# A change to a kernel

A Trainium2 kernel in raw Bass. Each change is traced through the code before it is run; then its result is given, and at the end why.

## The inputs

From the reference program:

~~~python
D_MODEL = 1024
BATCH = 1
SEQ = 1024
DEPTH = 1
DEC_BATCH = 1
DEC_SEQ = 32
PAST_LEN = 256
CHUNK = 64
HEAD_DIM = 64
H_A = 8
KV_A = 2
GROUP_A = H_A // KV_A
WINDOW = 128
WIN_CHUNKS = WINDOW // CHUNK
BAND = (WIN_CHUNKS + 1) * CHUNK
H_B = 8
SB_BLOCK = 128
N_BUCKETS = 32
MAX_DIST = 128
D_FF = ((8 * D_MODEL + 3 * 256 - 1) // (3 * 256)) * 256
W_QA = H_A * HEAD_DIM
W_KVA = KV_A * HEAD_DIM
W_B = H_B * HEAD_DIM
PROJ_SIZES = (W_QA, W_KVA, W_KVA, W_B, W_B, W_B, D_MODEL, D_MODEL)
PROJ_WIDTH = sum(PROJ_SIZES)
SCALE = 1.0 / math.sqrt(HEAD_DIM)
EPS = 1e-6
NEG = -1e30
kernel_name = 'hybrid_swa_sink_stickbreak_streaming_step'
_drawn_inputs = setup_inputs
def setup_inputs(seed: int = 0) -> dict:
    key = jax.random.key(seed)
    ks = jax.random.split(key, 20)
    f32 = jnp.float32
    nrm = lambda k, shape, s: jax.random.normal(k, shape, f32) * s
    gain = lambda k: 1.0 + nrm(k, (DEPTH, D_MODEL), 0.05)
    return {
        'x_prompt': nrm(ks[0], (BATCH, SEQ, D_MODEL), 1.0),
        'x_sample': nrm(ks[1], (DEC_BATCH, DEC_SEQ, D_MODEL), 1.0),
        'cache_swa_k': nrm(ks[2], (DEPTH, DEC_BATCH, WINDOW, KV_A, HEAD_DIM), 1.0),
        'cache_swa_v': nrm(ks[3], (DEPTH, DEC_BATCH, WINDOW, KV_A, HEAD_DIM), 1.0),
        'cache_sb_k': nrm(ks[4], (DEPTH, DEC_BATCH, PAST_LEN, H_B, HEAD_DIM), 1.0),
        'cache_sb_v': nrm(ks[5], (DEPTH, DEC_BATCH, PAST_LEN, H_B, HEAD_DIM), 1.0),
        'rel_bias': nrm(ks[6], (N_BUCKETS, H_A), 0.3),
        'attn_sink': nrm(ks[7], (DEPTH, H_A), 0.5),
        'norm_mix_pre': gain(ks[8]),
        'norm_mix_post': gain(ks[9]),
        'norm_ffn_pre': gain(ks[10]),
        'norm_ffn_post': gain(ks[11]),
        'w_in': nrm(ks[12], (DEPTH, D_MODEL, PROJ_WIDTH), D_MODEL ** -0.5),
        'w_branch_a': nrm(ks[13], (DEPTH, W_QA, D_MODEL), W_QA ** -0.5),
        'w_branch_b': nrm(ks[14], (DEPTH, W_B, D_MODEL), W_B ** -0.5),
        'w_out': nrm(ks[15], (DEPTH, D_MODEL, D_MODEL), D_MODEL ** -0.5),
        'w_gate_up': nrm(ks[16], (DEPTH, D_MODEL, 2 * D_FF), D_MODEL ** -0.5),
        'w_down': nrm(ks[17], (DEPTH, D_FF, D_MODEL), D_FF ** -0.5),
    }
def setup_inputs(seed=0):
    import zlib
    import numpy as np
    out = dict(_drawn_inputs(seed))
    spreads = {}
    factors = {'attn_sink': 64.0}
    for name, (base, spread) in spreads.items():
        noise = np.random.default_rng([zlib.crc32(name.encode()), seed]).standard_normal(out[name].shape)
        drawn = base * np.exp(spread * noise) if base else spread * noise
        out[name] = __import__('jax').numpy.asarray(drawn.astype(out[name].dtype))
    for name, factor in factors.items():
        out[name] = (out[name] * factor).astype(out[name].dtype)
    return out
~~~

## The kernel

This version passes the check below. Parts that the changes do not touch are left out, as marked.

~~~python
from contextlib import ExitStack
import math
import numpy as np
import concourse.bass as bass
from concourse import mybir
ACT = mybir.ActivationFunctionType
ALU = mybir.AluOpType
AX = mybir.AxisListType
F32 = mybir.dt.float32
F32R = mybir.dt.float32r
P = 128
D = 1024
SEQ = 1024
DEC = 32
PAST = 256
WINDOW = 128
CHUNK = 64
HD = 64
H_A, KV_A, H_B = 8, 2, 8
N_BUCKETS, MAX_DIST = 32, 128
D_FF = ((8 * D + 3 * 256 - 1) // (3 * 256)) * 256
# ... lines 22 to 27 stand in the diff
KT = D // P
NBLK = SEQ // P
NT = NBLK + 1
ROWS = [P] * NBLK + [DEC]
REL = 384
HALF = 512
FT = D_FF // P
# ... lines 35 to 37 left out
COL_KB, COL_VB = COL_QB + H_B * HD, COL_QB + 2 * H_B * HD
COL_GATE = COL_QB + 3 * H_B * HD
CREDIT = 2
def past(count):
    return count + CREDIT
def chunk(c):
    return slice(c * CW, (c + 1) * CW)
def toks(t):
    return slice(t * P, t * P + ROWS[t])
def token_rows(prompt, sample, t):
    return prompt[0, toks(t), :] if t < NBLK else sample[0, :, :]
def build(nc, x_prompt, x_sample, cache_swa_k, cache_swa_v, cache_sb_k, cache_sb_v, rel_bias, attn_sink,
# ... lines 50 to 56 left out
    def sem(name):
        return outer.enter_context(nc.semaphore(name))
    def sb(ctx, name, shape, dt=F32):
        return ctx.enter_context(nc.sbuf_tensor(name, shape, dt))
    def bank(ctx, name):
        return ctx.enter_context(nc.psum_tensor(name, [P, 512], F32))
    with ExitStack() as outer:
# ... lines 64 to 69 stand in the diff
            w_raw = sb(same, "w_raw", [P, 2, 3, KT, P])
        w_hi = sb(outer, "w_hi", [P, 3, KT, P], F32R)
        w_lo = sb(outer, "w_lo", [P, 3, KT, P], F32R)
        NX = 3
        with ExitStack() as same:
            xtok = sb(same, "xtok", [P, NX, D])
# ... lines 76 to 81 left out
        o_scope = outer.enter_context(ExitStack())
        ot = sb(o_scope, "ot", [P, KT, TOKENS])
        with ExitStack() as ctx:
# ... lines 85 to 87 left out
            wt = sb(ctx, "a_wt", [P, 2, 4, P])
# ... lines 89 to 94 left out
            NU = 7
# ... lines 96 to 98 left out
            qs = sb(ctx, "a_qs", [P, 4, TOKENS], F32R)
# ... lines 100 to 110 left out
            tb = [bank(ctx, f"a_tb{n}") for n in range(2)]
            ob = bank(ctx, "a_ob")
            tp = (*zb, *tb)
# ... lines 114 to 118 left out
            zeroed = sem("zeroed")
            ident_ready = sem("ident_ready")
# ... lines 121 to 138 left out
            stack_hi = sem("a_stack_hi")
# ... lines 140 to 142 left out
            kc_hi = sem("a_kc_hi")
            turned = sem("a_turned")
            tok_out = sem("a_tok_out")
            wt_out = sem("a_wt_out")
# ... lines 147 to 154 left out
            w_ready = sem("a_w_ready")
            o_done = sem("a_o_done")
            o_out = sem("a_o_out")
            gate_out = sem("a_gate_out")
            gate_stored = [sem(f"a_gate_stored{n}") for n in range(2)]
            kv_stored = sem("a_kv_stored")
            passed = sem("a_passed")
            NSTEP = 2 * NT
# ... lines 163 to 166 left out
            AHEAD, BETWEEN, FILL = 12, 8, (17, 6, 3)
            FILLED = AHEAD + 3 * BETWEEN
# ... lines 169 to 174 left out
            def _(sp):
                for mine in (kv_stored,):
                    sp.sem_inc(mine, CREDIT)
                def load(j, at):
                    sp.dma_start(w_raw[:, 1, SLOT[j], :, :], W[:, :, bass.ds(at, P)]).then_inc(raw_loaded[SLOT[j]], 16)
                for t, r in enumerate(ROWS):
# ... lines 181 to 196 left out
                with sp.Fori(0, KV_A) as g:
                    k_at, v_at, c_at = (sp.snap(g * HD + col) for col in (COL_KA, COL_VA, 0))
                    gate_at = [sp.snap(g * (4 * P) + (COL_GATE + j * P)) for j in range(NU - NPROJ)]
                    next_at = sp.snap(g * (COL_QB - 4 * HD) + 4 * HD)
                    sp.wait_ge(gemm_done, past(g * CH))
                    sp.sem_inc(passed, 1)
                    load(1, sp.snap(g * (4 * HD) + 2 * HD))
                    for half, at in enumerate((k_at, v_at)):
                        sp.dma_start(w_raw[:, 1, SLOT[2], :, half * HD:(half + 1) * HD], W[:, :, bass.ds(at, HD)]
                                     ).then_inc(raw_loaded[SLOT[2]], 16)
                    sp.wait_ge(o_done, past(g * NSTEP))
                    sp.sem_inc(passed, 1)
# ... lines 209 to 212 left out
                    for j in range(3):
                        sp.wait_ge(gemm_done, past(g * CH + (j + 1) * NCH))
                        sp.sem_inc(passed, 1)
                        load(3 + j, gate_at[j])
                    sp.wait_ge(tok_out, past(g * 4 + 3))
                    for dst, f in ((swa_k_prompt, 0), (swa_v_prompt, HD)):
                        sp.dma_start(dst[0, 0].rearrange("t h d -> t (h d)")[:, bass.ds(c_at, HD)],
                                     kv[:, NBLK - 1, f:f + HD]).then_inc(kv_stored, 16)
                    for dst, f in ((swa_k_sample, 0), (swa_v_sample, HD)):
                        sp.dma_start(dst[0, 0].rearrange("t h d -> t (h d)")[:, bass.ds(c_at, HD)],
                                     kv[0:DEC, NBLK, f:f + HD]).then_inc(kv_stored, 16)
                    sp.wait_ge(gemm_done, past(g * CH + 4 * NCH))
                    sp.sem_inc(passed, 1)
                    load(0, next_at)
                    sp.wait_ge(gemm_done, past(g * CH + 5 * NCH))
                    sp.sem_inc(passed, 1)
                    load(6, gate_at[3])
                sp.wait_ge(kv_stored, past(64 * KV_A))
                for n in range(2):
                    sp.wait_ge(gate_stored[n], past(16 * (GATES // 2) * KV_A))
            @block.gpsimd
            def _(pool):
                for mine in (lo_done,):
                    pool.sem_inc(mine, CREDIT)
                def lo(g, j):
                    pool.wait_ge(hi_done, past(g * NU + (j + 1)))
                    pool.tensor_tensor(w_lo[:, SLOT[j % NU], :, :], w_raw[:, 1, SLOT[j % NU], :, :], w_hi[:, SLOT[j % NU], :, :].bitcast(F32),
                                       ALU.subtract).then_inc(lo_done, 1)
                pool.memset(ident[:, :], 0.0).then_inc(zeroed, 1)
                pool.memset(epst[:, :], EPS).then_inc(ident_ready, 1)
# ... lines 243 to 248 stand in the diff
                pool.tensor_copy(bias[:, :, :], bass.AP(tensor=back.tensor, offset=back.offset + 2 * P - 1,
                                                        ap=[list(back.ap[0]), [2 * P, H_A], [-1, 2 * P]])).then_inc(bias_turned, 1)
                with pool.Fori(0, KV_A) as g:
                    for j in range(1, NU + 1):
                        lo(g, j)
            @block.scalar
            def _(act):
                for mine in (hi_done, stack_hi, kc_hi, wt_out, exps, o_out, gate_out, *gate_stored):
                    act.sem_inc(mine, CREDIT)
                def hi(g, j):
                    so_far, each = {0: (16, 0), 1: (16, 48), 2: (32, 48), 3: (32, 32), 4: (32, 48), 5: (48, 48), 6: (48, 48),
                                    7: (48, 32)}[j]
                    act.wait_ge(raw_loaded[SLOT[j % NU]], g * each + so_far)
                    act.activation(w_hi[:, SLOT[j % NU], :, :], w_raw[:, 1, SLOT[j % NU], :, :],
                                   ACT.Copy).then_inc(hi_done, 1)
                def gate_chunk(g, r):
                    c = r % NCH
                    act.wait_ge(gemm_done, past(g * CH + NPROJ * NCH + r + 1))
                    act.wait_ge(gate_stored[r % 2], past(g * (16 * (GATES // 2)) + 16 * (r // 2)))
                    act.activation(gst[:, r % 2, :], gm[c][:, 0:CW], ACT.Copy).then_inc(gate_out, 1)
                    act.wait_ge(gate_out, past(g * GATES + (r + 1)))
                    act.dma_start(gate_dram[bass.ds(g * 4 + r // NCH, 1), :, chunk(c)].rearrange("o p t -> (o p) t"),
                                  gst[:, r % 2, :]).then_inc(gate_stored[r % 2], 16)
                act.wait_ge(ident_ready, 1)
                act.activation(warm[:, :], epst[:, :], ACT.Sqrt)
                for t in range(NT + 1):
                    if t == 3:
                        hi(0, 0)
                    if t < NT:
                        r = ROWS[t]
# ... lines 279 to 284 left out
                        act.activation(stat[0:r, t, 1:2], stat[0:r, t, 0:1], ACT.Sqrt, bias=epst[0:r, 0:1],
                                       scale=1.0 / D).then_inc(rooted, 1)
                    if t >= 1:
                        for half in range(2):
                            n = 2 * (t - 1) + half
                            r = ROWS[t - 1]
                            act.wait_ge(h_turned, n + 1)
                            act.activation(x_hi[:, 4 * half:4 * half + 4, toks(t - 1)],
                                           tp[n % 4][:, :].rearrange("p (k t) -> p k t", t=P)[:, :, 0:r],
                                           ACT.Copy).then_inc(hi_ready, 1)
                with act.Fori(0, KV_A) as g:
                    hi(g, 1)
                    hi(g, 2)
                    for j in range(NPROJ):
                        for c in range(NCH):
                            act.wait_ge(gemm_done, past(g * CH + (NCH * j + c + 1)))
                            for a in range(2):
                                if j < 2:
                                    dst, src = qs[0:HD, 2 * j + a, chunk(c)], gm[c][a * HD:(a + 1) * HD, 0:CW]
                                else:
                                    dst, src = kh[a * HD:(a + 1) * HD, chunk(c)], gm[c][0:HD, 0:CW]
                                act.activation(dst, src, ACT.Copy).then_inc(stack_hi, 1)
                        hi(g, 3 + j)
                    act.wait_ge(turned, past(g * TURN + 4))
                    act.activation(kch[:, :], tb[1][:, 0:P], ACT.Copy).then_inc(kc_hi, 1)
                    sent = 0
                    for i in range(NT + 1):
# ... lines 312 to 316 left out
                        if i >= 1:
                            for t in range(2):
                                s, q = 2 * (i - 1) + t, ROWS[i - 1]
                                act.wait_ge(turned, past(g * TURN + (4 + s + 1)))
                                act.wait_ge(o_done, past(g * NSTEP + max(s - 1, 0)))
                                src = tb[s % 2][:, :].rearrange("p (n t) -> p n t", t=P)
# ... lines 323 to 328 left out
                                last.then_inc(wt_out, 1)
                            for t in range(2):
                                s, q = 2 * (i - 1) + t, ROWS[i - 1]
                                act.wait_ge(o_done, past(g * NSTEP + (s + 1)))
                                act.activation(ot[:, bass.ds(g * 2 + t, 1), toks(i - 1)].rearrange("p o t -> p (o t)"),
                                               ob[:, 0:q], ACT.Copy).then_inc(o_out, 1)
                        if i < NT:
                            for t in range(2):
                                s, q, b = 2 * i + t, ROWS[i], (2 * i + t) % NB
                                act.wait_ge(turned, past(g * TURN + (4 + s - NB + 1 if s >= NB else 0)))
                                act.wait_ge(neg_max, past(g * NSTEP + (s + 1)))
# ... lines 340 to 347 left out
            def _(pe):
# ... lines 349 to 459 left out
            def _(dve):
# ... lines 461 to 463 left out
                for t in range(NT + 1):
# ... lines 465 to 473 left out
                    if t >= 1:
                        for half in range(2):
# ... lines 476 to 478 left out
                            ks = slice(4 * half, 4 * half + 4)
                            dve.tensor_tensor(x_lo[:, ks, toks(t - 1)],
                                              tp[n % 4][:, :].rearrange("p (k t) -> p k t", t=P)[:, :, 0:r],
                                              x_hi[:, ks, toks(t - 1)].bitcast(F32), ALU.subtract).then_inc(lo_ready, 1)
# ... lines 483 to 491 left out
                with dve.Fori(0, KV_A) as g:
                    for j in range(NPROJ):
                        for c in range(NCH):
                            dve.wait_ge(stack_hi, past(g * ST + 2 * (NCH * j + c + 1)))
                            if j == 2:
                                dve.tensor_copy(kvt[:, chunk(c)], gm[c][:, 0:CW]).then_inc(kvt_ready, 1)
                            for a in range(2):
                                if j < 2:
                                    dve.tensor_tensor(qs[HD:P, 2 * j + a, chunk(c)], gm[c][a * HD:(a + 1) * HD, 0:CW],
                                                      qs[0:HD, 2 * j + a, chunk(c)].bitcast(F32), ALU.subtract).then_inc(stack_lo, 1)
# ... lines 502 to 505 left out
                    for n, blocks in enumerate((range(4), range(4, 8), range(8, 9))):
                        dve.wait_ge(turned, past(g * TURN + (n + 1)))
                        r, m = ROWS[blocks[0]], len(blocks)
                        dve.tensor_copy(kv[0:r, blocks[0]:blocks[0] + m, :],
                                        tb[n % 2][0:r, 0:m * P].rearrange("p (m f) -> p m f", f=P)).then_inc(tok_out, 1)
                    dve.wait_ge(kc_hi, past(g + 1))
                    dve.tensor_tensor(kcl[:, :], tb[1][:, 0:P], kch[:, :].bitcast(F32), ALU.subtract).then_inc(tok_out, 1)
                    dve.wait_ge(bias_ready, 2)
                    for i in range(NT):
                        q = ROWS[i]
                        for t in range(2):
                            s, b = 2 * i + t, (2 * i + t) % NB
                            heads = bass.ds(g * 4 + 2 * t, 2)
                            dve.wait_ge(z_done, past(g * NSTEP + (s + 1)))
                            dve.wait_ge(exps, past(g * (3 * NSTEP) + 3 * max(s - NB + 1, 0)))
                            z = zb[s % 2][0:q, :].rearrange("p (a k) -> p a k", a=2)[:, :, cols(i)]
                            dve.scalar_tensor_tensor(lg[0:q, b, :, cols(i)], z, SCALE, bias[0:q, heads, cols(i)],
                                                     ALU.mult, ALU.add).then_inc(z_out, 1)
                            dve.wait_ge(z_out, past(g * NSTEP + (s + 1)))
                            dve.tensor_reduce(st[0:q, b, 0, :], lg[0:q, b, :, cols(i)], AX.X, ALU.max).then_inc(row_max, 1)
                            dve.wait_ge(row_max, past(g * NSTEP + (s + 1)))
                            dve.scalar_tensor_tensor(st[0:q, b, 1, :], st[0:q, b, 0, :], -1.0, nsink[0:q, heads],
                                                     ALU.mult, ALU.min).then_inc(neg_max, 1)
                            dve.wait_ge(neg_max, past(g * NSTEP + (s + 1)))
                            dve.tensor_tensor(st[0:q, b, 2, :], st[0:q, b, 1, :], sink[0:q, heads], ALU.add).then_inc(sink_arg, 1)
                        for t in range(2):
                            s, b = 2 * i + t, (2 * i + t) % NB
                            dve.wait_ge(exps, past(g * (3 * NSTEP) + 3 * (s + 1)))
                            dve.tensor_tensor(st[0:q, b, 5, :], st[0:q, b, 3, :], st[0:q, b, 4, :], ALU.add).then_inc(den, 1)
                            dve.wait_ge(den, past(g * NSTEP + (s + 1)))
                            dve.reciprocal(st[0:q, b, 6, :], st[0:q, b, 5, :]).then_inc(inv, 1)
                            dve.wait_ge(inv, past(g * NSTEP + (s + 1)))
                            for a in range(2):
                                dve.tensor_scalar(pr[0:q, b, a, cols(i)], pr[0:q, b, a, cols(i)], st[0:q, b, 6, a:a + 1],
                                                  None, ALU.mult).then_inc(w_ready, 1)
        a_units_split = (lo_done, past(KV_A * NU + 1))
        a_multiplied = (gemm_done, past(KV_A * CH))
        a_gates_out = (gate_out, past(KV_A * GATES))
        a_logits_read = (z_out, past(KV_A * NSTEP))
        a_probs_out = (wt_out, past(KV_A * NSTEP))
        a_out = (o_out, past(KV_A * NSTEP))
        a_stored = ((kv_stored, past(64 * KV_A)), *((g, past(16 * (GATES // 2) * KV_A)) for g in gate_stored))
        m_raw = [w_raw[:, part, 2, :, :] for part in range(2)]
        m_raw_loaded = [sem(f"m_raw_loaded{n}") for n in range(2)]
        def load_branches(sp, it, j):
            for b, w in enumerate((w_branch_a, w_branch_b)):
                sp.dma_start(m_raw[j][:, b * (KT // 2):(b + 1) * (KT // 2), :], w[0].rearrange("(k p) n -> p k n", p=P)
                             [:, :, bass.ds(it * (2 * P) + j * P, P)]).then_inc(m_raw_loaded[j], 16)
        with ExitStack() as ctx:
            NU = 5
            NPROJ = 3
            SLOT = (0, 1, 2, 0, 1)
            qs = sb(ctx, "b_qs", [P, 2, TOKENS], F32R)
            kh = sb(ctx, "b_kh", [P, 2, TOKENS], F32R)
            kl = sb(ctx, "b_kl", [P, 2, TOKENS], F32R)
            kvt = sb(ctx, "b_kvt", [P, TOKENS])
            ktok = sb(ctx, "b_ktok", [P, NT, P])
            vtok = sb(ctx, "b_vtok", [P, NT, P])
            CB = PAST // P
            kc = sb(ctx, "b_kc", [P, 2, CB, P])
# ... lines 566 to 572 stand in the diff
            gst = sb(ctx, "b_gst", [P, 2, CW])
            gm = [bank(ctx, f"b_gm{n}") for n in range(NCH)]
            zb = [bank(ctx, f"b_zb{n}") for n in range(2)]
            tb = [bank(ctx, f"b_tb{n}") for n in range(2)]
            ob = bank(ctx, "b_ob")
            raw_loaded = [sem(f"b_raw_loaded{n}") for n in range(3)]
            hi_done = sem("b_hi_done")
            lo_done = sem("b_lo_done")
            gemm_done = sem("b_gemm_done")
            stack_hi = sem("b_stack_hi")
            stack_lo = sem("b_stack_lo")
            gate_out = sem("b_gate_out")
            gate_stored = [sem(f"b_gate_stored{n}") for n in range(2)]
            cache_loaded = sem("b_cache_loaded")
# ... lines 587 to 595 stand in the diff
            o_done = sem("b_o_done")
            o_out = sem("b_o_out")
            kv_stored = sem("b_kv_stored")
            passed = sem("b_passed")
            NIT = H_B // 2
            NSTEP = 2 * NT
            KEYS = [(i + 1) * P for i in range(NBLK)] + [PAST + DEC]
            PIECES = [1 if n <= 512 else 2 for n in KEYS]
# ... lines 604 to 620 stand in the diff
            @block.sync
            def _(sp):
# ... lines 623 to 629 stand in the diff
                                     src[:, 0:NBLK, :]).then_inc(kv_stored, 16)
                        sp.dma_start(dst_s[0, 0].rearrange("t h d -> t (h d)")[:, bass.ds(p * P, P)],
                                     src[0:DEC, NBLK, :]).then_inc(kv_stored, 16)
                sp.wait_ge(*a_multiplied)
                sp.wait_ge(*a_gates_out)
                sp.wait_ge(*a_out)
                with sp.Fori(0, NIT) as p:
                    for j in range(1, NU + 1):
                        sp.wait_ge(gemm_done, past(p * CH + {1: 0, 2: 0, 3: 1, 4: 2, 5: 4}[j] * NCH))
                        sp.sem_inc(passed, 1)
                        at = (p * P + COL_KB, p * P + COL_VB, p * (2 * P) + (COL_GATE + 8 * P), p * (2 * P) + (COL_GATE + 9 * P),
                              p * P + (COL_QB + P))[j - 1]
                        sp.dma_start(w_raw[:, 1, SLOT[j % NU], :, :], W[:, :, bass.ds(at, P)]
                                     ).then_inc(raw_loaded[SLOT[j % NU]], 16)
                        if j == 4:
                            store(p)
                        if j == 2:
                            sp.wait_ge(o_done, past(p * NT))
                            sp.sem_inc(passed, 1)
# ... lines 649 to 653 left out
                            sp.dma_start(vc[:, :, :], cache_sb_v[0, 0].rearrange("(b t) h d -> t b (h d)", t=P)
                                         [:, :, bass.ds(p * P, P)]).then_inc(cache_loaded, 16)
                for j in range(2):
                    load_branches(sp, 0, j)
                sp.wait_ge(kv_stored, past(64 * NIT))
                for n in range(2):
# ... lines 660 to 688 stand in the diff
                    act.wait_ge(*stored)
                def hi(p, j):
                    so_far, each = {1: (16, 32), 2: (16, 16), 3: (16, 32), 4: (32, 32), 5: (32, 32)}[j]
                    act.wait_ge(raw_loaded[SLOT[j % NU]], p * each + so_far)
                    act.activation(w_hi[:, SLOT[j % NU], :, :], w_raw[:, 1, SLOT[j % NU], :, :],
                                   ACT.Copy).then_inc(hi_done, 1)
                def gate_chunk(p, r):
                    c = r % NCH
                    act.wait_ge(gemm_done, past(p * CH + NPROJ * NCH + r + 1))
                    act.wait_ge(gate_stored[r % 2], past(p * (16 * (GATES // 2)) + 16 * (r // 2)))
                    act.activation(gst[:, r % 2, :], gm[c][:, 0:CW], ACT.Copy).then_inc(gate_out, 1)
                    act.wait_ge(gate_out, past(p * GATES + (r + 1)))
                    act.dma_start(gate_dram[bass.ds(p * 2 + (8 + r // NCH), 1), :, chunk(c)].rearrange("o p t -> (o p) t"),
                                  gst[:, r % 2, :]).then_inc(gate_stored[r % 2], 16)
                with act.Fori(0, NIT) as p:
                    hi(p, 1)
                    hi(p, 2)
                    for c in range(NCH):
                        act.wait_ge(gemm_done, past(p * CH + (c + 1)))
                        for a in range(2):
                            last = act.activation(qs[0:HD, a, chunk(c)], gm[c][a * HD:(a + 1) * HD, 0:CW], ACT.Copy)
                        last.then_inc(stack_hi, 1)
                    hi(p, 3)
                    for c in range(NCH):
                        act.wait_ge(gemm_done, past(p * CH + (NCH + c + 1)))
                        for a in range(2):
                            for half in range(2):
                                last = act.activation(kh[half * HD:(half + 1) * HD, a, chunk(c)],
                                                      gm[c][a * HD:(a + 1) * HD, 0:CW], ACT.Copy)
                        last.then_inc(stack_hi, 1)
                    hi(p, 4)
                    for a in range(2):
                        act.wait_ge(turned, past(p * NG + a + 1))
                        act.activation(kch[:, a, :], tb[a][:, 0:PAST], ACT.Copy).then_inc(kc_hi, 1)
                    sent = 0
                    for i in range(NT + 2):
                        if i < NT:
                            for a in range(2):
                                s, q, n = 2 * i + a, ROWS[i], KEYS[i]
# ... lines 728 to 734 stand in the diff
                                for j in range(PIECES[i]):
                                    at = SEQ - n + j * w
                                    act.wait_ge(z_done, past(p * NZ + piece(i, a, j) + 1))
                                    z = zb[piece(i, a, j) % 2][0:q, 0:w]
                                    act.activation(fail[0:q, s % NF, at:at + w], z, ACT.Sigmoid, scale=-SCALE)
                                    act.activation(wgt[0:q, s % NS, at:at + w], z, ACT.Sigmoid, scale=SCALE).then_inc(z_read, 1)
                        if i == 6:
                            hi(p, NU)
                        while sent < GATES and MM * (sent + 1) <= FILLED[min(i, NT + 1)]:
# ... lines 744 to 749 stand in the diff
            @block.tensor
            def _(pe):
                for mine in (gemm_done, turned, z_done, o_done):
                    pe.sem_inc(mine, CREDIT)
                def gemm(p, j, c):
                    for k in range(KT):
                        for n, (w, x) in enumerate(((w_hi, x_hi), (w_lo, x_hi), (w_hi, x_lo))):
                            last = pe.matmul(gm[c][:, 0:CW], w[:, SLOT[j], k, :], x[:, k, chunk(c)],
# ... lines 758 to 764 stand in the diff
                def gates(p, first, count):
                    for m in range(first, min(first + count, GATE_MM)):
                        j, c, k, n = 3 + m // (NCH * MM), m // MM % NCH, m % MM // 3, m % 3
                        if m % (NCH * MM) == 0:
                            pe.wait_ge(lo_done, past(p * NU + (j + 1)))
                        if m % MM == 0 and j == 3:
                            pe.wait_ge(stack_lo, past(p * (3 * NCH) + (2 * NCH + c + 1)))
                        elif m % MM == 0:
                            pe.wait_ge(gate_out, past(p * GATES + (m // MM - NCH + 1)))
# ... lines 774 to 780 left out
                    pe.wait_ge(*read)
                with pe.Fori(0, NIT) as p:
                    first = 0
                    pe.wait_ge(lo_done, past(p * NU + 1))
                    for c in range(NCH):
# ... lines 786 to 792 stand in the diff
                        last.then_inc(turned, 1)
                    pe.wait_ge(lo_done, past(p * NU + 2))
                    for c in range(NCH):
                        pe.wait_ge(stack_lo, past(p * (3 * NCH) + (c + 1)))
                        gemm(p, 1, c)
                    pe.wait_ge(lo_done, past(p * NU + 3))
                    for c in range(NCH):
                        pe.wait_ge(stack_lo, past(p * (3 * NCH) + (NCH + c + 1)))
                        gemm(p, 2, c)
                        if c == 1:
                            pe.wait_ge(stack_lo, past(p * (3 * NCH) + 2 * NCH))
                            for n, blocks in enumerate((range(4), range(4, 8), range(8, 9))):
                                tok_group(p, 2 + n, blocks)
                    for i in range(NT + 1):
                        if i < NT:
                            for a in range(2):
                                q, n = ROWS[i], KEYS[i]
                                w = n // PIECES[i]
                                for j in range(PIECES[i]):
                                    if a and FILL[i][0]:
                                        gates(p, first, FILL[i][0])
                                        first += FILL[i][0]
                                    z = zb[piece(i, a, j) % 2][0:q, :]
                                    pe.wait_ge(z_read, past(p * NZ + max(piece(i, a, j) - 1, 0)))
                                    if i < NBLK:
                                        parts = [(z[:, 0:w], kh, kl, slice(j * w, (j + 1) * w))]
                                    else:
                                        parts = [(z[:, 0:PAST], kch, kcl, slice(0, PAST)),
# ... lines 821 to 827 stand in the diff
                        if i == 0:
                            pe.wait_ge(stack_lo, past(p * (3 * NCH) + 3 * NCH))
                            for n, blocks in enumerate((range(4), range(4, 8), range(8, 9))):
                                tok_group(p, 5 + n, blocks)
                        else:
                            b0, q = blocks_of(i - 1), ROWS[i - 1]
                            for g in range(GROUPS[i - 1]):
                                for a in range(2):
                                    s, n = 2 * (i - 1) + a, group(i - 1, a, g)
                                    if g and FILL[i][2]:
                                        gates(p, first, FILL[i][2])
# ... lines 839 to 849 stand in the diff
                        first += FILL[i][3]
# ... lines 851 to 857 stand in the diff
                                    for a in range(2):
                                        last = pe.matmul(ob[a * HD:(a + 1) * HD, 0:q], v[:, a * HD:(a + 1) * HD],
                                                         wt[0:w, g, a, m, 0:q], start=(b == 0), stop=(b == len(b0) - 1))
                            last.then_inc(o_done, 1)
            @block.vector
            def _(dve):
                for mine in (stack_lo, turned_out, scanned, w_ready):
                    dve.sem_inc(mine, CREDIT)
# ... lines 866 to 868 left out
                dve.memset(fail[:, :, SEQ:SEQ + 1], 1.0).then_inc(edge_ready, 1)
                def tok_out(p, n, dst, blocks):
                    dve.wait_ge(turned, past(p * NG + n + 1))
                    r, m = ROWS[blocks[0]], len(blocks)
                    dve.tensor_copy(dst[0:r, blocks[0]:blocks[0] + m, :],
                                    tb[n % 2][0:r, 0:m * P].rearrange("p (m f) -> p m f", f=P)).then_inc(turned_out, 1)
                with dve.Fori(0, NIT) as p:
                    for c in range(NCH):
                        dve.wait_ge(stack_hi, past(p * (2 * NCH) + (c + 1)))
                        for a in range(2):
                            last = dve.tensor_tensor(qs[HD:P, a, chunk(c)], gm[c][a * HD:(a + 1) * HD, 0:CW],
                                                     qs[0:HD, a, chunk(c)].bitcast(F32), ALU.subtract)
                        last.then_inc(stack_lo, 1)
                    for c in range(NCH):
                        dve.wait_ge(stack_hi, past(p * (2 * NCH) + (NCH + c + 1)))
# ... lines 884 to 890 left out
                    for a in range(2):
                        dve.wait_ge(kc_hi, past(p * 2 + a + 1))
                        dve.tensor_tensor(kcl[:, a, :], tb[a][:, 0:PAST], kch[:, a, :].bitcast(F32), ALU.subtract).then_inc(turned_out, 1)
                    dve.wait_ge(kv_stored, past(p * 64))
                    for n, blocks in enumerate((range(4), range(4, 8), range(8, 9))):
                        tok_out(p, 2 + n, ktok, blocks)
                    for c in range(NCH):
                        dve.wait_ge(gemm_done, past(p * CH + (2 * NCH + c + 1)))
                        dve.tensor_copy(kvt[:, chunk(c)], gm[c][:, 0:CW]).then_inc(stack_lo, 1)
# ... lines 900 to 922 stand in the diff
                                dve.wait_ge(scanned, past(p * NSTEP + (s + 1)))
                                w = wgt[0:q, s % NS, SEQ - n:SEQ]
                                dve.tensor_tensor(w, w, fail[0:q, s % NF, SEQ - n + 1:SEQ + 1], ALU.mult).then_inc(w_ready, 1)
# ... lines 926 to 932 stand in the diff
        with ExitStack() as ctx:
            M_U = 2
            M_NIT = KT // M_U
            M_UC = M_U * NCH
            HT = KT // 2
            G = 2
            NU = 3 * G
            NIT = FT // G
# ... lines 941 to 953 left out
            a_sample = sb(ctx, "f_a_sample", [P, G, 2 * DEC], F32R)
# ... lines 955 to 961 left out
            tenants = [KT * TOKENS * 2 + 4 * TOKENS + 6 * CW, G * TOKENS * 2 + G * 2 * DEC + 9 * CW + NT * D + 5 * D]
            sb(ctx, "spacer", [P, tenants[0] - tenants[1]])
            raw = sb(ctx, "f_raw", [P, 2, D])
            o_raw = [w_raw[:, part, slot, :, :].rearrange("p k n -> p (k n)") for slot in (2, 1) for part in range(2)]
# ... lines 966 to 979 left out
            tb = [bank(ctx, f"o_tb{n}") for n in range(2)]
# ... lines 981 to 1008 left out
            turned = sem("o_turned")
# ... lines 1010 to 1033 left out
            passed = sem("f_passed")
            WGU = w_gate_up[0].rearrange("(k p) n -> p k n", p=P)
            @block.sync
            def _(sp):
                def load(it, j):
                    if j < 2 * G:
                        src = WGU[:, :, bass.ds(it * (G * P) + (j // 2 * P + j % 2 * D_FF), P)]
                        sp.dma_start(raw[:, j % 2, :].rearrange("p (k n) -> p k n", n=P), src).then_inc(raw_loaded[j % 2], 16)
                    else:
                        src = w_down[0, bass.ds(it * (G * P) + (j - 2 * G) * P, P), :]
# ... lines 1044 to 1103 left out
            def _(pool):
# ... lines 1105 to 1129 left out
                def lo(it, j):
                    pool.wait_ge(hi_done, past(it * NU + (j + 1)))
                    pool.tensor_tensor(w_lo[:, j % 3, :, :].rearrange("p k n -> p (k n)"), raw[:, j % 2, :], w_hi[:, j % 3, :, :].rearrange("p k n -> p (k n)").bitcast(F32),
                                       ALU.subtract).then_inc(lo_done, 1)
# ... lines 1134 to 1164 left out
            def _(act):
# ... lines 1166 to 1239 left out
                for t in range(NT + 1):
# ... lines 1241 to 1247 left out
                    if t < NT:
# ... lines 1249 to 1254 left out
                        act.activation(o_stat[0:r, t, 3:4], o_stat[0:r, t, 2:3], ACT.Sqrt, bias=epst[0:r, 0:1],
                                       scale=1.0 / D).then_inc(o_rooted, 1)
# ... lines 1257 to 1261 left out
                        act.activation(o_stat[0:r, t, 6:7], o_stat[0:r, t, 5:6], ACT.Sqrt, bias=epst[0:r, 0:1],
                                       scale=1.0 / D).then_inc(o_rooted, 1)
# ... lines 1264 to 1267 left out
                for t, r in enumerate(ROWS):
# ... lines 1269 to 1273 left out
                    act.activation(stat[0:r, t, 1:2], stat[0:r, t, 0:1], ACT.Sqrt, bias=epst[0:r, 0:1],
                                   scale=1.0 / D).then_inc(rooted, 1)
            @block.tensor
            def _(pe):
# ... lines 1278 to 1294 left out
                def down(it):
                    pe.wait_ge(lo_done, past(it * NU + NU))
                    for t, r in enumerate(ROWS):
# ... lines 1298 to 1300 left out
                        for half in range(2):
                            b = 2 * t + half
                            pe.wait_ge(dn_free, it * DN + (b + 1))
                            for f in range(G):
                                s = (2 * G + f) % 3
                                if t == NBLK:
                                    hi, lo = (w[:, s, 4 * half:4 * half + 4, :].rearrange("p k n -> p (k n)")
# ... lines 1308 to 1380 left out
            def _(dve):
# ... lines 1382 to 1408 left out
                for t in range(NT + 1):
                    if t >= 1:
                        for half in range(2):
                            n = 2 * (t - 1) + half
                            ks = slice(4 * half, 4 * half + 4)
# ... lines 1414 to 1514 left out
~~~

## The check

Each version is built for the chip and then run in the instruction-level simulator with its race detector on. The run must end, and the outputs must be finite and agree with the reference within bounds. A version can fail by a data race, a semaphore race, a deadlock, NaN or inf, wrong values, a read of memory that it has not written, or a refusal by the build. The simulator fills memory that was never written with NaN and refuses most reads of bytes that still belong to an earlier tile.

## Change 1, to the kernel above

~~~diff
--- before.py
+++ after.py
@@ -22,6 +22,7 @@
 SCALE = 1.0 / math.sqrt(HD)
 EPS = 1e-6
 NEG = -1e30
+HIDE = -2.0 ** 100
 TOKENS = SEQ + DEC
 NCH = 3
 CW = TOKENS // NCH
@@ -64,6 +65,8 @@
         block = outer.enter_context(nc.Block())
         ident = sb(outer, "ident", [P, P])
         epst = sb(outer, "epst", [P, 1])
+        ident_r = sb(outer, "ident_r", [P, P], F32R)
+        hide = sb(outer, "hide", [P, P], F32R)
         x_hi = sb(outer, "x_hi", [P, KT, TOKENS], F32R)
         x_lo = sb(outer, "x_lo", [P, KT, TOKENS], F32R)
         with ExitStack() as same:
@@ -243,6 +246,12 @@
                 pool.wait_ge(zeroed, 1)
                 pool.affine_select(out=ident[:, :], in_=ident[:, :], compare_op=ALU.not_equal, fill=1.0, base=0,
                                    pattern=[[-1, P]], channel_multiplier=1).then_inc(ident_ready, 1)
+                pool.memset(hide[:, :].bitcast(F32), 0.0).then_inc(zeroed, 1)
+                pool.wait_ge(zeroed, 2)
+                pool.affine_select(out=hide[:, :], in_=hide[:, :].bitcast(F32), compare_op=ALU.is_gt, fill=HIDE, base=0,
+                                   pattern=[[-1, P]], channel_multiplier=1).then_inc(ident_ready, 1)
+                pool.wait_ge(ident_ready, 2)
+                pool.tensor_copy(ident_r[:, :], ident[:, :]).then_inc(ident_ready, 1)
                 lo(0, 0)
                 pool.wait_ge(bias_loaded, 16)
                 back = bias_back[:, :, :]
@@ -566,7 +575,7 @@
             vc = sb(ctx, "b_vc", [P, CB, P])
             kch = sb(ctx, "b_kch", [P, 2, PAST], F32R)
             kcl = sb(ctx, "b_kcl", [P, 2, PAST], F32R)
-            NF, NS = 2, 3
+            NF, NS = 3, 3
             fail = sb(ctx, "b_fail", [P, NF, SEQ + 1])
             wgt = sb(ctx, "b_wgt", [P, NS, SEQ])
             wt = sb(ctx, "b_wt", [P, 2, 2, 4, P])
@@ -587,9 +596,9 @@
             kc_hi = sem("b_kc_hi")
             turned = sem("b_turned")
             turned_out = sem("b_turned_out")
+            wt_out = sem("b_wt_out")
             z_done = sem("b_z_done")
             z_read = sem("b_z_read")
-            masked = sem("b_masked")
             scanned = sem("b_scanned")
             w_ready = sem("b_w_ready")
             edge_ready = sem("b_edge_ready")
@@ -604,17 +613,19 @@
             NZ = 2 * sum(PIECES)
             NTOK = 8
             GROUPS = [-(-n // 512) for n in KEYS]
-            NG = NTOK + 2 * sum(GROUPS)
+            NW = 2 * sum(GROUPS)
+            NG = NTOK + NW
             CH = NU * NCH
             GATES = (NU - NPROJ) * NCH
             GATE_MM = GATES * MM
-            FILL = [(0, 3, 0, 3)] * 4 + [(3, 4, 0, 4)] + [(5, 2, 4, 4)] * 3 + [(0, 12, 4, 4), (0, 5, 0, 5)]
-            FILLED = [sum(2 * n + m + 2 * g + l for n, m, g, l in FILL[:e]) for e in range(NT + 2)]
+            FILL = [(4, 4, 0, 0)] + [(4, 6, 0, 5)] * 3 + [(3, 4, 0, 5)] + [(3, 4, 2, 4)] * 3 + [(3, 5, 2, 3), (0, 4, 0, 0)]
+            FILLED = [sum(n * (PIECES + [0])[e] + m + 2 * g * ((GROUPS + [1])[e - 1] - 1) + l
+                          for e, (n, m, g, l) in enumerate(FILL[:last])) for last in range(NT + 2)]
             W = w_in[0].rearrange("(k p) n -> p k n", p=P)
             def piece(i, a, j):
                 return 2 * sum(PIECES[:i]) + a * PIECES[i] + j
             def group(i, a, g):
-                return NTOK + 2 * sum(GROUPS[:i]) + 2 * g + a
+                return 2 * sum(GROUPS[:i]) + 2 * g + a
             def blocks_of(i):
                 n = KEYS[i]
                 return [(SEQ - n + b * P, min(P, n - b * P)) for b in range(-(-n // P))]
@@ -623,7 +634,7 @@
                 for mine in (kv_stored,):
                     sp.sem_inc(mine, CREDIT)
                 def store(p):
-                    sp.wait_ge(turned_out, past(p * NG + NTOK))
+                    sp.wait_ge(turned_out, past(p * NTOK + NTOK))
                     sp.sem_inc(passed, 1)
                     for dst, dst_s, src in ((sb_k_prompt, sb_k_sample, ktok), (sb_v_prompt, sb_v_sample, vtok)):
                         sp.dma_start(dst[0, 0].rearrange("(b t) h d -> t b (h d)", t=P)[:, :, bass.ds(p * P, P)],
@@ -660,29 +671,17 @@
                     sp.wait_ge(gate_stored[n], past(16 * (GATES // 2) * NIT))
             @block.gpsimd
             def _(pool):
-                pool.sem_inc(masked, CREDIT)
                 pool.sem_inc(lo_done, past(1))
                 def lo(p, j):
                     pool.wait_ge(hi_done, past(p * NU + (j + 1)))
                     pool.tensor_tensor(w_lo[:, SLOT[j % NU], :, :], w_raw[:, 1, SLOT[j % NU], :, :], w_hi[:, SLOT[j % NU], :, :].bitcast(F32),
                                        ALU.subtract).then_inc(lo_done, 1)
                 with pool.Fori(0, NIT) as p:
-                    for j in range(1, NU):
+                    for j in range(1, NU + 1):
                         lo(p, j)
-                    for i in range(NT):
-                        for a in range(2):
-                            s, q = 2 * i + a, ROWS[i]
-                            pool.wait_ge(z_read, past(p * NZ + piece(i, a, PIECES[i])))
-                            pool.sem_inc(passed, 1)
-                            for buf, slot, fill in ((fail, s % NF, 1.0), (wgt, s % NS, 0.0)):
-                                diag = buf[0:q, slot, SEQ - q:SEQ]
-                                pool.affine_select(out=diag, in_=diag, compare_op=ALU.is_gt, fill=fill, base=0,
-                                                   pattern=[[-1, q]], channel_multiplier=1).then_inc(masked, 1)
-                        if i == 6:
-                            lo(p, NU)
             @block.scalar
             def _(act):
-                for mine in (stack_hi, gate_out, kc_hi, z_read, o_out, *gate_stored):
+                for mine in (stack_hi, gate_out, kc_hi, z_read, wt_out, o_out, *gate_stored):
                     act.sem_inc(mine, CREDIT)
                 act.sem_inc(hi_done, past(1))
                 for stored in a_stored:
@@ -728,7 +727,7 @@
                                 act.wait_ge(w_ready, past(p * NSTEP + max(s - NF + 1, 0)))
                                 if s >= NS:
                                     i3, a3 = (s - NS) // 2, (s - NS) % 2
-                                    act.wait_ge(turned, past(p * NG + group(i3, a3, GROUPS[i3] - 1) + 1))
+                                    act.wait_ge(turned, past(p * NG + NTOK + group(i3, a3, GROUPS[i3] - 1) + 1))
                                 else:
                                     act.wait_ge(turned, past(p * NG))
                                 w = n // PIECES[i]
@@ -744,6 +743,17 @@
                             gate_chunk(p, sent)
                             sent += 1
                         if 1 <= i <= NT:
+                            q, b0 = ROWS[i - 1], blocks_of(i - 1)
+                            act.wait_ge(o_done, past(p * NT + (i - 1)))
+                            for g in range(GROUPS[i - 1]):
+                                for a in range(2):
+                                    act.wait_ge(turned, past(p * NG + NTOK + group(i - 1, a, g) + 1))
+                                    src = tb[a][:, :].rearrange("p (m t) -> p m t", t=P)
+                                    full = [m for m, (_, w) in enumerate(b0[4 * g:4 * g + 4]) if w == P]
+                                    last = act.activation(wt[:, g, a, 0:len(full), 0:q], src[:, 0:len(full), 0:q], ACT.Copy)
+                                    if q < P:
+                                        last = act.activation(wt[0:DEC, g, a, CB, 0:q], src[0:DEC, CB, 0:q], ACT.Copy)
+                                    last.then_inc(wt_out, 1)
                             act.wait_ge(o_done, past(p * NT + i))
                             act.activation(ot[:, bass.ds(p + H_A // 2, 1), toks(i - 1)].rearrange("p o t -> p (o t)"),
                                            ob[:, 0:ROWS[i - 1]], ACT.Copy).then_inc(o_out, 1)
@@ -758,7 +768,7 @@
                                              start=(k == 0 and n == 0), stop=(k == KT - 1 and n == 2))
                     last.then_inc(gemm_done, 1)
                 def tok_group(p, n, blocks):
-                    pe.wait_ge(turned_out, past(p * NG + n - 1))
+                    pe.wait_ge(turned_out, past(p * NTOK + n - 1))
                     for m, i in enumerate(blocks):
                         last = pe.transpose(tb[n % 2][0:ROWS[i], m * P:(m + 1) * P], kvt[:, toks(i)], ident[:, :])
                     last.then_inc(turned, 1)
@@ -786,7 +796,7 @@
                         pe.wait_ge(gate_out, past(p * GATES - (c < 2)))
                         gemm(p, 0, c)
                     pe.wait_ge(cache_loaded, p * 80 + 80)
-                    pe.wait_ge(turned_out, past(p * NG))
+                    pe.wait_ge(wt_out, past(p * NW))
                     for a in range(2):
                         for b in range(CB):
                             last = pe.transpose(tb[a][:, b * P:(b + 1) * P], kc[:, a, b, :], ident[:, :])
@@ -821,7 +831,11 @@
                                                  (z[:, PAST:PAST + DEC], kh, kl, toks(NBLK))]
                                     for out, hi, lo, ks in parts:
                                         pe.matmul(out, qs[:, a, toks(i)], hi[:, a, ks], start=True, stop=False)
-                                        last = pe.matmul(out, qs[:, a, toks(i)], lo[:, a, ks], start=False, stop=True)
+                                        last = pe.matmul(out, qs[:, a, toks(i)], lo[:, a, ks], start=False,
+                                                         stop=j < PIECES[i] - 1 or i == NBLK and ks.start == 0)
+                                    if j == PIECES[i] - 1:
+                                        edge = z[:, w - q:w]
+                                        last = pe.matmul(edge, ident_r[:, 0:q], hide[:, 0:q], start=False, stop=True)
                                     last.then_inc(z_done, 1)
                         gates(p, first, FILL[i][1])
                         first += FILL[i][1]
@@ -839,11 +853,14 @@
                                         first += FILL[i][2]
                                     if g == 0:
                                         pe.wait_ge(w_ready, past(p * NSTEP + (s + 1)))
-                                    pe.wait_ge(turned_out, past(p * NG + n - 1))
+                                    if n < 2:
+                                        pe.wait_ge(turned_out, past(p * NTOK + NTOK))
+                                    else:
+                                        pe.wait_ge(wt_out, past(p * NW + n - 1))
                                     if q < P:
                                         pe.sem_inc(passed, 1)
                                     for m, (col, w) in enumerate(b0[4 * g:4 * g + 4]):
-                                        last = pe.transpose(tb[n % 2][0:w, m * P:m * P + q], wgt[0:q, s % NS, col:col + w],
+                                        last = pe.transpose(tb[a][0:w, m * P:m * P + q], wgt[0:q, s % NS, col:col + w],
                                                             ident[0:q, 0:q])
                                     last.then_inc(turned, 1)
                         gates(p, first, FILL[i][3])
@@ -851,7 +868,7 @@
                         if i >= 1:
                             pe.wait_ge(o_out, past(p * NT + (i - 1)))
                             for g in range(GROUPS[i - 1]):
-                                pe.wait_ge(turned_out, past(p * NG + group(i - 1, 1, g) + 1))
+                                pe.wait_ge(wt_out, past(p * NW + group(i - 1, 1, g) + 1))
                                 for m, (col, w) in enumerate(b0[4 * g:4 * g + 4]):
                                     b = 4 * g + m
                                     v = vtok[0:w, b, :] if i - 1 < NBLK else vc[:, b, :] if b < CB else vtok[0:w, NBLK, :]
@@ -900,23 +917,10 @@
                     for n, blocks in enumerate((range(4), range(4, 8), range(8, 9))):
                         tok_out(p, 5 + n, vtok, blocks)
                     for i in range(NT + 1):
-                        if i >= 1:
-                            q, b0 = ROWS[i - 1], blocks_of(i - 1)
-                            dve.wait_ge(o_done, past(p * NT + (i - 1)))
-                            for g in range(GROUPS[i - 1]):
-                                for a in range(2):
-                                    n = group(i - 1, a, g)
-                                    dve.wait_ge(turned, past(p * NG + n + 1))
-                                    src = tb[n % 2][:, :].rearrange("p (m t) -> p m t", t=P)
-                                    full = [m for m, (_, w) in enumerate(b0[4 * g:4 * g + 4]) if w == P]
-                                    last = dve.tensor_copy(wt[:, g, a, 0:len(full), 0:q], src[:, 0:len(full), 0:q])
-                                    if q < P:
-                                        last = dve.tensor_copy(wt[0:DEC, g, a, CB, 0:q], src[0:DEC, CB, 0:q])
-                                    last.then_inc(turned_out, 1)
                         if i < NT:
                             for a in range(2):
                                 s, q, n = 2 * i + a, ROWS[i], KEYS[i]
-                                dve.wait_ge(masked, past(p * (2 * NSTEP) + 2 * (s + 1)))
+                                dve.wait_ge(z_read, past(p * NZ + piece(i, a, PIECES[i])))
                                 f = fail[0:q, s % NF, SEQ - n:SEQ]
                                 back = bass.AP(tensor=f.tensor, offset=f.offset + n - 1, ap=[list(f.ap[0]), [-1, n]])
                                 dve.tensor_tensor_scan(back, back, back, 1.0, ALU.mult, ALU.min).then_inc(scanned, 1)
@@ -926,7 +930,7 @@
         b_units_split = (lo_done, past(NIT * NU + 1))
         b_gates_out = (gate_out, past(NIT * GATES))
         b_scores_read = (z_read, past(NIT * NZ))
-        b_turned_out = (turned_out, past(NIT * NG))
+        b_turned_out = (wt_out, past(NIT * NW))
         b_out = (o_out, past(NIT * NT))
         b_kv_stored = (kv_stored, past(64 * NIT))
         o_scope.close()
~~~

### Trace

**1. Inventory, in diff order.**
- Constant `HIDE = -2.0 ** 100`.
- New outer SBUF tiles `ident_r` and `hide`, [128,128] F32R.
- Pool prologue fills both and adds increments on `zeroed` and `ident_ready`.
- `NF` goes from 2 to 3, so `fail` gains a slot.
- Semaphore `wt_out` is added and `masked` is removed.
- New `NW`, `NG`, `FILL`, `FILLED` and `group` numbering.
- `store` waits on `p * NTOK + NTOK`.
- Pool's mask loop is removed, and `lo(p, NU)` moves into the j loop.
- ACT uses the new `turned` offset and takes over the PSUM to `wt` copies.
- PE gets new `tok_group` and cache waits, a third score matmul on the edge block, and `tb[a]` transposes waiting on `turned_out` or `wt_out`.
- DVE loses the copies and waits on `z_read`. `b_turned_out` is now `wt_out`.

**2. Prologue.** `zeroed` counts the `ident` memset, then the `hide` memset. `wait_ge(zeroed, 2)` therefore covers the memset before the select. `ident_ready` counts `epst`, `ident`, `hide`, `ident_r`, all from Pool. Pool waits for 2 before copying `ident`, and counts from one queue arrive as epst then ident. The first PE reader of `ident_r` and `hide` is in phase B, after waits on `lo_done`. `lo(0, 0)` is queued on Pool behind both writers, and many later Pool units must finish as well. The operands are SBUF only, so GpSimd's lack of PSUM access is not touched.

**3. Mask value.** The select keeps 0 where p - j > 0 and writes HIDE where j >= p. The product with the identity gives out[m,n] = hide[m,n], the same triangle Pool masked before. sigmoid(-SCALE·z) becomes 1 and sigmoid(SCALE·z) becomes 0, both finite. For i=0, w=128 and the edge is columns 0:128. For i=4, w=320 and the second piece's edge is 192:320. For decode, w=288 and q=32, so the edge is 256:288 with 128 contraction rows and 32 outputs. All agree with the old slice `SEQ - q:SEQ`.

**4. Accumulation bits.** Decode part 0 writes 0:256, then part 1 starts with `start=True` on 256:288. The Trainium skill's page on PSUM says that a first matmul clears the bank's bits but not its data. Part 0 already has both terms, so its data survives. Part 1 sets the bits of 256:288 and the edge matmul adds there. For the other blocks, the edge lies inside columns whose bits the first matmul set. In the last piece of those blocks the stop flag stays off on columns outside the edge; that page reports no hardware effect of it.

**5. Space in phase B.** `fail` is 3·1025·4 = 12300 bytes. The B tiles printed are qs, kh, kl 25344; kvt 4224; ktok and vtok 9216; kc 2048; vc 1024; kch and kcl 4096; fail 12300; wgt 12288; wt 8192; gst 2816, for 81548 in all. The outer tiles are 1540 for the small ones, x 67584, ot 33792 and w_hi with w_lo 24576. `w_raw` is allocated in a `same` scope and has exactly the bytes of w_hi with w_lo, which reads as an overlay. The sum is then 209040 against about 212,800 usable, leaving about 3,800. Outer tiles in omitted lines could add to this; no overflow is shown.

**6. `turned_out` and `wt_out`.** DVE increments `turned_out` by 2 (kcl) + 3 + 3 = 8 = NTOK per iteration. `tok_group` n=2 waits for 1, the kcl reader of tb[0]; n=7 waits for 6, the reader of group 5 on tb[1]. Weight groups 0 and 1 wait for all 8. Group n >= 2 waits for `wt_out` n-1, which includes group n-2, the last one on the same bank since parity equals a. NW = 2(4 + 8 + 1) = 26, and ACT increments once per (g, a), so that agrees. `turned` gains 2+6+26 = 34 = NG. The `wt` overwrite waits for `o_done` i-1, the last reader.

**7. `fail` slots.** ACT at s waits for `w_ready` s-2, the step three back. NSTEP=18 is divisible by 3, so slots line up across iterations. DVE's wait changes from `masked` to `z_read` after the last piece, which covers both sigmoids. Column SEQ is memset for all slots.

**8. Does the fill table still issue every gate matmul?** GATES = 2·3 = 6. `MM` is defined in omitted lines, but `k = m % MM // 3` must span KT = 8 values with three products each, so MM = 24 and GATE_MM = 144. The old table under the old formula gives 24 + 14 + 72 + 24 + 10 = 144, confirming it.

For the new table, PIECES = 1,1,1,1,2,2,2,2,1 and GROUPS = 1,1,1,1,2,2,2,2,1:
- e=0: 4+4 = 8.
- e=1..3: 4+6+5 = 15 each, cumulative 53.
- e=4: 3·2+4+5 = 15, cumulative 68.
- e=5..7: 3·2+4+2·2·1+4 = 18 each, cumulative 122.
- e=8: 3·1+5+4+3 = 15, cumulative 137.
- e=9: 4, cumulative 141.

**9. Is the formula or the loop different?** The PE loop calls `gates(p, first, FILL[i][0])` once per piece with a=1, `[1]` once, `[2]` for each a when g>0, and `[3]` once. That is the formula term by term. For e=8, PIECES[8] is 1 because KEYS[8]=288. The total is 141, and m = 141, 142, 143 are never issued. The tensor block goes directly from `last.then_inc(o_done, 1)` to `@block.vector`, so no flush follows. The clamp `min(first + count, GATE_MM)` only caps excess.

**10. Consequence in p=0.** Gate chunk r=5 covers m 120..143 and lacks its last three matmuls, so its completion is never signalled. Leaving credit aside, `gemm_done` ends at 9 + 5 = 14 instead of 15. ACT's `while` at i=10 tests 24·6 = 144 <= 141, which is false. `sent` stops at 5 and `gate_out` stays at 5.

**11. p=1.** PE runs `pe.wait_ge(gate_out, past(p * GATES - (c < 2)))`. For c=0 and c=1 this needs 5 and passes, bringing `gemm_done` to 16. For c=2 it needs 6. ACT serves c=0 on `gemm_done` 16, then waits for 17, which only gemm c=2 can supply. PE waits for ACT's sixth `gate_out`, and ACT's gate chunks come later in its stream. Neither can move. SP's wait for 15 is met late by gemm c=0, which is behind p=0's gates on PE, so no earlier race appears there.

**12. Other ring.** Within an iteration, ACT reads scores i before copying weights i-1, and PE issues scores i before transposes i-1. Those waits resolve, and `lo(p, NU)` only awaits `hi` at i=6.

**13. Weighing.** The mask, the banks and the handover to ACT hold on the printed lines. Space is close but not shown to overflow. The fill table is three matmuls short on every schedule, which should stop PE and ACT in the second trip of phase B. The forecast is a deadlock.

Verdict before the run: it deadlocks (chance of passing: 5 in 100).

### Result

The version deadlocked.

~~~text
DeadlockException: Deadlock detected!
simulate(): machine quiescent with 23 timeline(s) still parked — deadlock:
  core 0 I-2676: parked on SemWait { wait: SyncWait { sync_type: semaphore, id: 159, ant_name: Some("b_gemm_done"), wait_mode: sem_ge_reg, wait_value: None, wait_reg: Some("SP_tmp_2673") }, receive_overhead_ns: 0 }
  core 0 I-2785: parked on SemWait { wait: SyncWait { sync_type: semaphore, id: 157, ant_name: Some("b_hi_done"), wait_mode: sem_ge_reg, wait_value: None, wait_reg: Some("Pool_tmp_2782") }, receive_overhead_ns: 35 }
  core 0 I-3114: parked on SemWait { wait: SyncWait { sync_type: semaphore, id: 167, ant_name: Some("b_turned"), wait_mode: sem_ge_reg, wait_value: None, wait_reg: Some("Activation_tmp_3110") }, receive_overhead_ns: 4 }
  core 0 I-3988: parked on SemWait { wait: SyncWait { sync_type: semaphore, id: 169, ant_name: Some("b_wt_out"), wait_mode: sem_ge_reg, wait_value: None, wait_reg: Some("PE_tmp_3882") }, receive_overhead_ns: 29 }
[cut]
~~~

## Trying a fix

The message parks ACT on b_turned and PE on b_wt_out; SP's b_gemm_done and Pool's b_hi_done follow. In p=0 at i=5, ACT's score slot for s=11 is that of s=8, so it waits for the last group of (4, a=0), group 10. PE's group 10 needs `wt_out` 9 before refilling tb[0], but ACT has counted 8: its copy of group 8 stands after all scores of i=5. Moving the copies from DVE into ACT closed this ring, which step 12 passes over. Group g=0 must be copied between ACT's a=0 and a=1 scores. This needs no fourth `wgt` slot of 4096 bytes, against about 3,800 estimated free. Steps 8 to 11 give a separate shortage, 141 of 144 gate matmuls; the last FILL entry is mended too.

~~~diff
--- before.py
+++ after.py
@@ -619,5 +619,5 @@
             GATES = (NU - NPROJ) * NCH
             GATE_MM = GATES * MM
-            FILL = [(4, 4, 0, 0)] + [(4, 6, 0, 5)] * 3 + [(3, 4, 0, 5)] + [(3, 4, 2, 4)] * 3 + [(3, 5, 2, 3), (0, 4, 0, 0)]
+            FILL = [(4, 4, 0, 0)] + [(4, 6, 0, 5)] * 3 + [(3, 4, 0, 5)] + [(3, 4, 2, 4)] * 3 + [(3, 5, 2, 3), (0, 7, 0, 0)]
             FILLED = [sum(n * (PIECES + [0])[e] + m + 2 * g * ((GROUPS + [1])[e - 1] - 1) + l
                           for e, (n, m, g, l) in enumerate(FILL[:last])) for last in range(NT + 2)]
@@ -700,4 +700,16 @@
                     act.dma_start(gate_dram[bass.ds(p * 2 + (8 + r // NCH), 1), :, chunk(c)].rearrange("o p t -> (o p) t"),
                                   gst[:, r % 2, :]).then_inc(gate_stored[r % 2], 16)
+                def weights(p, i, groups):
+                    q, b0 = ROWS[i], blocks_of(i)
+                    act.wait_ge(o_done, past(p * NT + i))
+                    for g in groups:
+                        for a in range(2):
+                            act.wait_ge(turned, past(p * NG + NTOK + group(i, a, g) + 1))
+                            src = tb[a][:, :].rearrange("p (m t) -> p m t", t=P)
+                            full = [m for m, (_, w) in enumerate(b0[4 * g:4 * g + 4]) if w == P]
+                            last = act.activation(wt[:, g, a, 0:len(full), 0:q], src[:, 0:len(full), 0:q], ACT.Copy)
+                            if q < P:
+                                last = act.activation(wt[0:DEC, g, a, CB, 0:q], src[0:DEC, CB, 0:q], ACT.Copy)
+                            last.then_inc(wt_out, 1)
                 with act.Fori(0, NIT) as p:
                     hi(p, 1)
@@ -725,4 +737,6 @@
                             for a in range(2):
                                 s, q, n = 2 * i + a, ROWS[i], KEYS[i]
+                                if a and i:
+                                    weights(p, i - 1, range(1))
                                 act.wait_ge(w_ready, past(p * NSTEP + max(s - NF + 1, 0)))
                                 if s >= NS:
@@ -744,15 +758,5 @@
                             sent += 1
                         if 1 <= i <= NT:
-                            q, b0 = ROWS[i - 1], blocks_of(i - 1)
-                            act.wait_ge(o_done, past(p * NT + (i - 1)))
-                            for g in range(GROUPS[i - 1]):
-                                for a in range(2):
-                                    act.wait_ge(turned, past(p * NG + NTOK + group(i - 1, a, g) + 1))
-                                    src = tb[a][:, :].rearrange("p (m t) -> p m t", t=P)
-                                    full = [m for m, (_, w) in enumerate(b0[4 * g:4 * g + 4]) if w == P]
-                                    last = act.activation(wt[:, g, a, 0:len(full), 0:q], src[:, 0:len(full), 0:q], ACT.Copy)
-                                    if q < P:
-                                        last = act.activation(wt[0:DEC, g, a, CB, 0:q], src[0:DEC, CB, 0:q], ACT.Copy)
-                                    last.then_inc(wt_out, 1)
+                            weights(p, i - 1, range(int(i < NT), GROUPS[i - 1]))
                             act.wait_ge(o_done, past(p * NT + i))
                             act.activation(ot[:, bass.ds(p + H_A // 2, 1), toks(i - 1)].rearrange("p o t -> p (o t)"),
~~~

After ACT reads scores (i, 0), PE can finish scores i and both g=0 transposes of i-1. Their copies then free both banks before ACT asks for group (i-1, 0, last). Group order and the 26 counts per trip stay, and no tile grows. The new FILL sum is 144, so the sixth gate chunk completes and ACT serves it at i=10. The remaining risk is a race or value fault after the old stopping point, or something in left-out lines. Chance of passing: 84 in 100.

The patched version passed the check.

The run confirms that the ring is gone; the `FILL` hunk was not tested alone, and the patched version was not run on a chip. "Group g=0 must be copied between" is too strong: `NF, NS = 2, 4` would move the awaited block back to i-2, with 4 bytes fewer. The patch gives up overlap: at i = 1 to 8 ACT's second score read waits for both g=0 copies, though only a=0's, and only at two-group blocks, closes the ring.

## Why change 1 failed

A wait must not depend on an instruction queued later on the same engine. This follows from the code's own semaphore counts against in-order ACT issue (the Trainium skill's PSUM page: strict FIFO). In the starting kernel the same `NS` = 3 wait was safe because DVE made the copies and could free the bank while ACT waited. A chip would hang as well; not run.

The trace in hindsight. The outcome was right by a wrong cause: steps 8 to 11 decided it, on a fill shortage that stops the second trip, which PE and ACT never reach. The counts that step 10 gives for the end of p=0, such as "`sent` stops at 5", are not reached in the run either: ACT and PE stop at i=5. Step 12, "Those waits resolve", is false from the first block with two groups on. In step 13 "the handover to ACT hold" falls with it, as does "should stop PE and ACT in the second trip"; they stop in the first. The shortage recounts as the trace has it, with `MM` inferred since its definition is left out, but its hang was not run. The patched version does not have it: the e = 9 entry grows from 4 to 7, giving 144. Step 5 rested on left-out lines; the build reached simulation.

To carry over. When PSUM copies move to an engine that also waits on the transposes feeding them, check the reuse distance at every block: the awaited group must not need a copy queued later on that same engine.
